# A change to a kernel

A Trainium2 kernel in raw Bass. Each change is traced through the code before it is run; then its result is given, and at the end why.

## The inputs

From the reference program:

~~~python
D_MODEL = 1024
BATCH = 1
SEQ = 1024
DEPTH = 2
DEC_BATCH = 8
DEC_SEQ = 8
PAST_LEN = 8192
PAGE_SIZE = 128
GLA_HEADS = 4
GLA_DK = 32
GLA_DV = 64
GLA_WIDTH = GLA_HEADS * GLA_DV
GLA_LOWRANK = 16
GLA_GATE_TAU = 16.0
GLA_CHUNK = 32
LRU_WIDTH = 256
LRU_BLOCKS = 4
LRU_BLOCK_W = LRU_WIDTH // LRU_BLOCKS
CONV_WIDTH = 4
LRU_C = 8.0
MLA_HEADS = 8
MLA_NOPE = 64
MLA_ROPE = 32
MLA_V = 64
MLA_WIDTH = MLA_HEADS * MLA_V
MLA_Q_LORA = 256
MLA_KV_LORA = 128
ROPE_THETA = 10000.0
ATTN_Q_BLOCK = 128
MIX_WIDTH = GLA_WIDTH + LRU_WIDTH + MLA_WIDTH
D_FF = -(-8 * D_MODEL // (3 * 256)) * 256
DEEPNORM_ALPHA = (2.0 * DEPTH) ** 0.25
DEEPNORM_BETA = (8.0 * DEPTH) ** -0.25
IN_SIZES = (GLA_HEADS * GLA_DK, GLA_HEADS * GLA_DK, GLA_WIDTH, GLA_WIDTH, GLA_LOWRANK,
            LRU_WIDTH, LRU_WIDTH, MLA_Q_LORA, MLA_KV_LORA, MLA_ROPE)
IN_COLS = sum(IN_SIZES)
kernel_name = 'hybrid_gla_rglru_mla_deepnorm_adaln_step'
~~~

The reference program's inputs, by name, type and shape:

~~~text
x_prompt: float32 [1, 1024, 1024]
x_sample: float32 [8, 8, 1024]
c_prompt: float32 [1, 1024]
c_sample: float32 [8, 1024]
state_gla: float32 [2, 8, 4, 32, 64]
state_lru: float32 [2, 8, 256]
state_conv: float32 [2, 8, 3, 256]
cache_ckv: float32 [2, 640, 128, 128]
cache_krope: float32 [2, 640, 128, 32]
page_table: int32 [8, 64]
ln_in_g: float32 [1024]
ln_in_b: float32 [1024]
w_ada: float32 [2, 1024, 6144]
b_ada: float32 [2, 6144]
w_in: float32 [2, 1024, 1712]
gla_w_gate: float32 [2, 16, 128]
gla_b_gate: float32 [2, 128]
gla_norm_g: float32 [2, 64]
lru_conv_w: float32 [2, 4, 256]
lru_conv_b: float32 [2, 256]
lru_w_a: float32 [2, 4, 64, 64]
lru_b_a: float32 [2, 256]
lru_w_x: float32 [2, 4, 64, 64]
lru_b_x: float32 [2, 256]
lru_lambda: float32 [2, 256]
mla_q_norm_g: float32 [2, 256]
mla_w_uq: float32 [2, 256, 8, 96]
mla_kv_norm_g: float32 [2, 128]
mla_w_uk: float32 [2, 128, 8, 64]
mla_w_uv: float32 [2, 128, 8, 64]
w_out: float32 [2, 1024, 1024]
ln1_g: float32 [2, 1024]
ln1_b: float32 [2, 1024]
ffn_w_gu: float32 [2, 1024, 5632]
ffn_w_down: float32 [2, 2816, 1024]
ln2_g: float32 [2, 1024]
ln2_b: float32 [2, 1024]
~~~

## The kernel

This version passes the check below. Parts that the changes do not touch are left out, as marked.

~~~python
from contextlib import ExitStack
import numpy as np
import concourse.bass as bass
from concourse import mybir
F32 = mybir.dt.float32
BF16 = mybir.dt.bfloat16
F32R = mybir.dt.float32r
I32 = mybir.dt.int32
ALU = mybir.AluOpType
ACT = mybir.ActivationFunctionType
AX = mybir.AxisListType
P = 128
D = 1024
KD = D // P
DEPTH = 2
assert DEPTH == 2
TP = 1024
SB, ST = 8, 8
TS = SB * ST
T = TP + TS
NBLK = 9
SMP = NBLK - 1
# ... lines 23 to 29 left out
H, NOPE, ROPE, VD = 8, 64, 32, 64
# ... lines 31 to 49 left out
C_CM, C_ONE, C_SM, C_RT, C_RC, C_CS, C_RM, C_SEL, C_II, C_N = 1164, 1292, 1420, 1932, 2220, 3308, 3820, 3828, 3837, 3901
# ... lines 51 to 92 left out
def build(nc, a, out, n_phys):
    ctx = ExitStack()
    with ctx:
        base0 = -(-nc.sbuf_base // 64) * 64
        def at(name, off, shape, dt=F32):
            return nc.alloc_sbuf_tensor_at(name, shape, dt, offset=base0 + off)[:]
# ... lines 99 to 102 left out
        CST = at("consts", o_c, [P, C_N])
# ... lines 104 to 120 left out
        o_small = o
# ... lines 122 to 137 left out
        PSUM = ctx.enter_context(nc.psum_tensor("psum", [P, 8, 512], F32))
        def bank(i, n=1):
            return PSUM[:, i:i + n, :].rearrange("p b x -> p (b x)")
# ... lines 141 to 144 left out
        def sem(name):
            s = held[-1].enter_context(nc.semaphore(name))
            taken.append(s.num)
            return s
# ... lines 149 to 178 left out
        LT_ORDER = (0, 1, 2, 3, 6, 7, 8, 4, 5)
# ... lines 180 to 186 left out
        def row_norm(name, y_row, g_row, b_row, added, yc):
# ... lines 188 to 210 left out
            def finish(dve, lk, blk):
                n = rows(LT_ORDER[blk])
                dve.wait_ge(st, blk + 1)
                dve.scalar_tensor_tensor(y_row(blk)[0:n], halves(ln_psum(blk)[0:n]), MV[0:n, blk % 2, 0:1],
                                         halves(g_row[0:n]), ALU.subtract, ALU.mult).then_inc(nm, 1)
# ... lines 216 to 218 left out
                dve.scalar_tensor_tensor(y_row(blk)[0:n], y_row(blk)[0:n], RS[0:n, blk % 2, :], halves(b_row[0:n]),
                                         ALU.mult, ALU.add).then_inc(yc, 1)
# ... lines 221 to 223 left out
        def group_norm(name, zr, g_col, b_col, sh, sc, added, rows_at, back_psum):
# ... lines 225 to 231 left out
            order = LT_ORDER if late else range(NBLK)
# ... lines 233 to 305 left out
            def samples(dve):
# ... lines 307 to 312 left out
                dve.tensor_tensor(hs, hs, bc(ADA[:, sh:sh + KD, 1:9], ST), ALU.add).then_inc(md[1], 1)
# ... lines 314 to 328 left out
        def modulate_samples(eng, done, sh, sc):
# ... lines 330 to 334 left out
            for c in range(KD):
                hs = HT[:, c, TP:T].rearrange("p (b t) -> p b t", b=SB)
                eng.tensor_tensor(hs, hs, bc(ADA[:, sh + c, 1:9], ST), ALU.add).then_inc(done, 1)
# ... lines 338 to 354 left out
        def ada_vectors(eng, done, ps, m_0, m_1):
            eng.tensor_tensor(ADA[:, m_0:m_1], ps[:, m_0 * 9:m_1 * 9].rearrange("p (m n) -> p m n", n=9),
                              bc(PRM[:, Q_ADA + m_0:Q_ADA + m_1], 9), ALU.add).then_inc(done, 1)
# ... lines 358 to 363 left out
        def of(name, at=None):
# ... lines 365 to 462 left out
        def stage_in():
# ... lines 464 to 490 left out
            s_xs, s_wg, s_li, s_out, s_g1, s_z, s_st, s_cv = (sem(x) for x in (
# ... lines 492 to 504 left out
            with nc.Block() as block:
                @block.sync
                def _(sp):
                    sp.dma_start(WAR, of("w_in_A")).then_inc(s_wa, 16)
                    if layer[0] == 0:
                        sp.dma_start(CST[:, P:C_SEL], a["consts"][:, P:C_SEL]).then_inc(s_rest, 16)
# ... lines 511 to 636 left out
                def _(act):
# ... lines 638 to 679 left out
                    def silu():
                        act.wait_ge(s_z, 1)
# ... lines 682 to 748 left out
                def _(dve):
                    def split(j):
                        dve.wait_ge(s_th, j + 1)
                        dve.tensor_tensor(WTL[j % 3].bitcast(F32R), WTR[j % 3], WTH[j % 3],
                                          ALU.subtract).then_inc(s_tl, 1)
# ... lines 754 to 778 left out
                    def gate_kept(g, x):
# ... lines 780 to 783 left out
                        dve.scalar_tensor_tensor(gb[0:n, b0 * P:b0 * P + w], bank(g % 8)[0:n, 0:w], 0.0,
                                                 gx[0:n, b0 * P:b0 * P + w], ALU.min, ALU.subtract).then_inc(s_ev[1], 1)
# ... lines 786 to 815 left out
                    def scan(c):
# ... lines 817 to 825 left out
                        dve.tensor_tensor_scan(XC[:, c], an, u, 0.0, ALU.mult, ALU.add).then_inc(s_h, 1)
# ... lines 827 to 833 left out
                    for k in range(k_0, KD):
                        dve.wait_ge(s_bh, k + 1 - k_0)
                        dve.tensor_tensor(WBL[:, k].bitcast(F32R), WBR[:, k], wbh(k), ALU.subtract).then_inc(s_bl, 1)
                        dve.wait_ge(s_hh, k + 1 - k_0)
                        dve.tensor_tensor(HIL[:, k].bitcast(F32R), HT[:, k], HIN[:, k], ALU.subtract).then_inc(s_hl, 1)
                    for k in range(KD):
                        dve.wait_ge(s_ah, k + 1)
                        dve.tensor_tensor(WAL[:, k].bitcast(F32R), WAR[:, k], WAH[:, k], ALU.subtract).then_inc(s_al, 1)
                    for g, (kind, i, n) in enumerate(items):
# ... lines 843 to 848 left out
                        if (kind, i) == ("A", 3):
                            if layer[0] == 0:
                                dve.wait_ge(s_rest, 16)
                                dve.tensor_copy(BC, CST[:, C_CM:C_CM + P])
# ... lines 853 to 868 left out
                    for b in range(SB if layer[0] == 0 else 0):
                        dve.tensor_scalar(IDX[:, b, 0:NCH], bc(PT[:, b], NCH), float(2 * NCH), None, ALU.mult)
                        lk(dve.tensor_scalar(IDX[:, b, NCH:NCH + 1], PT[:, b:b + 1], 2.0, None, ALU.mult))
                        lk(dve.tensor_tensor(IDX[:, b, :], IDX[:, b, :], IBASE, ALU.add))
                @block.gpsimd
                def _(pool):
# ... lines 875 to 881 left out
                    pool.memset(TOKA[TS:P, SMP, :], 0.0).then_inc(s_z, 1)
                    pool.wait_ge(s_z, 1)
# ... lines 884 to 920 left out
        assert o <= (end - 1024) // 32 * 32, (o, end)
# ... lines 922 to 926 left out
        def stage_gla():
            s_si, s_out, s_z, s_mx = sem("gla_states_in"), sem("gla_stored"), sem("gla_zeroed"), sem("lru_mixed")
# ... lines 929 to 931 left out
            s_oc, s_k2, s_n, s_sq, s_og, s_t, s_tc, s_td = (sem(x) for x in (
# ... lines 933 to 938 left out
            PARTS = [(0, 4), (4, 7), (7, NBLK)]
            turns = [(c, b0, b1) for b0, b1 in PARTS for c in range(2)]
            PER_STEP = ADA_PER_STEP[len(pairs)]
            assert sum(PER_STEP) == len(pairs)
# ... lines 943 to 948 left out
            with nc.Block() as block:
                @block.sync
                def _(sp):
# ... lines 952 to 954 left out
                    sp.wait_ge(s_s, SEQ.index(SMP) + 1)
# ... lines 956 to 960 left out
                def _(pool):
                    pool.memset(OG[TS:P, SMP, :], 0.0).then_inc(s_z, 1)
                    pool.wait_ge(s_z, 1)
                    pool.memset(QB, 0.0).then_inc(s_z, 1)
                    pool.memset(SR[:, 0, :], 0.0).then_inc(s_z, 1)
                    pool.memset(SBD, 0.0).then_inc(s_z, 1)
                    pool.wait_ge(s_mx, 2)
                    pool.memset(SBS, 0.0).then_inc(s_z, 1)
                @block.tensor
                def _(pe):
                    def cumulate(p):
# ... lines 972 to 977 left out
                        pe.matmul(ps[:, 0:2 * n], GB[0:n, blk, :], CST[0:n, cg:cg + 2 * n], start=True, stop=True)
                        pe.matmul(ps[0:n, 2 * P:3 * P], CST[0:n, cl:cl + n], GB[0:n, blk, :], start=True, stop=True)
                        pe.transpose(ps[0:n, 3 * P:4 * P], GKT[:, blk * P:blk * P + n], ident).then_inc(s_cum, 1)
                    def attend(p):
# ... lines 982 to 987 left out
                        def update(c):
                            b = slice(GC * c, GC * c + GC)
                            for h in range(H_GLA):
                                k = slice(DK * h, DK * h + DK)
# ... lines 992 to 1005 left out
                        for b in range(SB):
                            for h in range(H_GLA):
                                k = slice(DK * h, DK * h + DK)
# ... lines 1009 to 1011 left out
                    def output(p):
# ... lines 1013 to 1022 left out
                        for c in range(nch):
                            if blk < SMP:
                                b = slice(GC * c, GC * c + GC)
                                ins = pe.matmul(bank(3)[b, 0:256], Q2[:, p % 3, b], SBD[:, p % 2 * 4 + c, :],
                                                start=False, stop=True, skip_group_check=True)
                            else:
                                half, b = c % 2, SB // 2 * (c % 2) + c // 2
                                r = slice(32 * half, 32 * half + 32)
# ... lines 1031 to 1033 left out
                    def turn(g):
                        c, b0, b1 = turns[g]
                        for b in range(b0, b1):
                            n = rows(b)
                            ins = pe.transpose(bank(TURN_BANK[g])[:, (b - b0) * P:(b - b0) * P + n], OG[0:n, b, c * P:c * P + P],
                                               CST[0:n, C_ID:C_ID + n])
                        ins.then_inc(s_t, 1)
# ... lines 1041 to 1064 left out
                    for g in range(len(turns)):
                        pe.wait_ge(s_og, g // 2 + 1)
                        turn(g)
                def turned(eng, copy, g, done):
                    c, b0, b1 = turns[g]
                    w = min(b1 * P, T) - b0 * P
                    eng.wait_ge(s_t, g + 1)
                    copy(HT[:, c, b0 * P:b0 * P + w], bank(TURN_BANK[g])[:, 0:w]).then_inc(done, 1)
                @block.scalar
                def _(act):
                    def blocks_of(p):
                        blk = SEQ[p]
                        if p == 0:
                            act.wait_ge(s_z, 4)
                        if blk < SMP:
                            act.wait_ge(s_s, p + 1)
                        else:
                            act.wait_ge(s_si, 16)
                            act.wait_ge(s_z, 5)
                        if p >= 2:
                            act.wait_ge(s_o, p - 1)
                        for h in range(H_GLA):
                            k = slice(DK * h, DK * h + DK)
# ... lines 1088 to 1105 left out
                    def keep(p):
# ... lines 1107 to 1109 left out
                        if blk == SMP:
                            act.wait_ge(s_z, 1)
# ... lines 1112 to 1120 left out
                    for s in range(1, NBLK + 2):
# ... lines 1122 to 1134 left out
                        if s in RMS_AT:
                            rms(RMS_AT.index(s))
                    rms(2)
                    for g in range(1, len(turns), 2):
                        turned(act, act.copy, g, s_tc)
                @block.vector
                def _(dve):
                    lk = chain(dve, "gla_dve")
                    dve.memset(bank(6)[:, 0:256], 0.0).then_inc(s_az, 1)
                    def first(p):
# ... lines 1145 to 1156 left out
                        if blk == SMP:
                            lk(ins)
                            dve.tensor_tensor(Q2M, Q2[:, p % 3, 0:n].unsqueeze(1).to_broadcast([P, SB, TS]),
                                              CST[:, C_CS:C_CS + 512].rearrange("p (b t) -> p b t", b=SB), ALU.mult)
                            dve.tensor_tensor(K2M, K2[0:TS, p % 2, :].unsqueeze(1).to_broadcast([TS, SB, P]),
                                              bc(CST[0:TS, C_RM:C_RM + SB], P), ALU.mult).then_inc(s_k2, 1)
                    def second(p):
# ... lines 1164 to 1168 left out
                        for h in range(H_GLA):
                            b = slice(DK * h, DK * h + DK)
                            ins = dve.tensor_tensor(QB[b, p % 2, h, 0:n], GQT[b, t0:t0 + n], x[b, 4, 0:n], ALU.mult)
                        ins.then_inc(s_f, 1)
                    def mask(p):
# ... lines 1174 to 1177 left out
                        dve.tensor_tensor(AM[0:n, p % 2, :, 0:n],
                                          bank(2)[0:n, 0:H_GLA * n].rearrange("s (h t) -> s h t", h=H_GLA),
                                          CST[0:n, cm:cm + n].unsqueeze(1).to_broadcast([n, H_GLA, n]),
                                          ALU.mult).then_inc(s_am, 1)
                    def states(p):
# ... lines 1183 to 1185 left out
                        if blk == SMP:
# ... lines 1187 to 1189 left out
                            dve.tensor_tensor(SSC, SSC, bank(4).rearrange("p (b v) -> p b v", b=SB),
                                              ALU.add).then_inc(s_s, 1)
# ... lines 1192 to 1194 left out
                        for c in range(P // GC):
                            k = 4 * blk + c
                            ins = dve.scalar_tensor_tensor(SR[:, (k + 1) % 12, :], SR[:, k % 12, :],
                                                           x[:, ch * c + ch - 1:ch * c + ch],
                                                           bank(4 + c % 2)[:, DV * (c // 2):DV * (c // 2) + DV],
                                                           ALU.mult, ALU.add)
# ... lines 1201 to 1204 left out
                    def squares(i):
                        b0, b1 = PARTS[i]
                        dve.wait_ge(s_oc, max(SEQ.index(b) for b in range(b0, b1)) + 1)
                        x = GSQ[:, 0:b1 - b0, :]
                        if i == 2:
                            dve.wait_ge(s_z, 1)
                        lk(dve.tensor_tensor(x, OG[:, b0:b1], OG[:, b0:b1], ALU.mult))
                        dve.tensor_reduce(GS[:, H_GLA * b0:H_GLA * b1], x.rearrange("p b (h v) -> p (b h) v", h=H_GLA),
                                          AX.X, ALU.add).then_inc(s_n, 1)
# ... lines 1214 to 1222 left out
                    dve.wait_ge(s_z, 3)
                    first(0)
                    second(0)
                    for s in range(1, NBLK + 2):
# ... lines 1227 to 1232 left out
                        if s in MIXED_AT:
                            c = MIXED_AT.index(s)
# ... lines 1235 to 1244 left out
                    for g in range(0, len(turns), 2):
                        turned(dve, dve.tensor_copy, g, s_td)
# ... lines 1247 to 1254 left out
        HP = H // 2
# ... lines 1256 to 1258 left out
        assert o <= o_tokb, (o, o_tokb)
# ... lines 1260 to 1262 left out
        QT = at("qT", o, [P, 4, T]); o += up(4 * T * 4)
        KT = at("kT", o, [96, 4, TP]); o += up(4 * TP * 4)
        o_wuq = o
        WUQ = at("w_uq", o, [P, 2, H, P]); o += up(2 * H * P * 4)
        WUK1 = at("w_uk_1", o, [P, 4 * NOPE]); o += up(4 * NOPE * 4)
        assert o <= end, (o, end)
        PRL = at("probs_long", o_tokb, [P, 2, TP])
        PRS = at("probs_short", o_tokb + 2 * TP * 4, [P, 2, TP // 2])
# ... lines 1271 to 1288 stand in the diff
                "scores_in_psum", "max_ready", "probs_ready", "sum_inverted", "probs_scaled"))
            s_pt, s_pc, s_o, s_or = (sem(x) for x in ("probs_turned", "probsT_ready", "o_in_psum", "o_read"))
            s_sn, s_nc, s_pf = sem("scores_new_psum"), sem("scores_new_kept"), sem("first_pages_in")
            turns = [(kind, g, 0) for g in range(3) for kind in "kc"]
            turns += [("q", g, c) for g in range(3) for c in range(2)] + [("w", 0, 0), ("w", 1, 0)]
            t_act = [g for g, (kind, _, c) in enumerate(turns) if kind in "kw" or kind == "c" and g < 4]
            t_dve = [g for g in range(len(turns)) if g not in t_act]
            def turn_read(g):
                return (s_ta, t_act.index(g) + 1) if g in t_act else (s_td, t_dve.index(g) + 1)
# ... lines 1298 to 1301 left out
            NI, PER = len(items), 2 * SMP
            proj = [("k", 0, 0), ("k", 1, 0)] + [("q", n, f) for n in (2, 0, 1) for f in range(2)] + [("l", 0, 0), ("l", 0, 1)]
            AHEAD = 6
            NPJ = len(proj)
            order = [(hp, j) for hp in range(HP) for j in range(NPJ)]
# ... lines 1307 to 1309 left out
            for hp, at_items in SPREAD.items():
                for j, x in enumerate(at_items):
                    pj_at.setdefault((hp - 1) * PER + x, []).append((hp, j))
            v_at = {0: (0, 1), 1: (2, 3, 4), 2: (5, 6, 7)}
            on_dve = [i for i, (hp, j) in enumerate(order) if proj[j][0] in "kq"]
            on_pool = [i for i, (hp, j) in enumerate(order) if proj[j][0] == "q"]
# ... lines 1316 to 1327 left out
            with nc.Block() as block:
# ... lines 1329 to 1336 left out
                    sp.dma_start(of("kr_sample"), kr[0:TS, SMP, :]).then_inc(s_out, 16)
                    sp.dma_start(of("ckv_prompt").rearrange("(b p) l -> p b l", p=P), kv[:, 0:SMP]).then_inc(s_out, 16)
                    sp.dma_start(of("ckv_sample"), kv[0:TS, SMP, :]).then_inc(s_out, 16)
                    sp.wait_ge(s_out, 64)
                @block.gpsimd
                def _(pool):
                    lk = chain(pool, "mla_pool")
# ... lines 1344 to 1371 stand in the diff
                    page_rows(pool, 0).then_inc(s_pf, 16)
                    rope_rows(pool, 0).then_inc(s_pf, 16)
                    pool.wait_ge(s_pf, 32)
                @block.tensor
                def _(pe):
                    for g, (kind, i, c) in enumerate(turns):
# ... lines 1378 to 1384 stand in the diff
                                ins = pe.transpose(bank(g % 8)[0:NOPE, h * P:h * P + P],
                                                   (WUK0, WUK1)[i][:, h * NOPE:h * NOPE + NOPE], ident)
                        elif kind == "k":
                            for x, b in enumerate(blocks(i)):
                                ins = pe.transpose(bank(g % 8)[0:ROPE, x * P:x * P + rows(b)], KRN[0:rows(b), b, :],
                                                   CST[0:rows(b), C_ID:C_ID + rows(b)])
                        else:
                            lo = B_KV if kind == "c" else B_DQ + c * P
                            for x, b in enumerate(blocks(i)):
                                ins = pe.transpose(bank(g % 8)[:, x * P:x * P + rows(b)], TOKB[0:rows(b), b, lo:lo + P],
                                                   CST[0:rows(b), C_ID:C_ID + rows(b)])
                        ins.then_inc(s_t, 1)
                    pe.wait_ge(s_ta, len(t_act))
                    pe.wait_ge(s_td, len(t_dve))
                    pe.wait_ge(s_inq, 16)
                    def project(i):
                        hp, j = order[i]
                        kind, n, f = proj[j]
                        prev = before(i)
                        if prev is not None:
                            pe.wait_ge(s_pa, prev + 1)
                            if prev in on_dve:
                                pe.wait_ge(s_pd, on_dve.index(prev) + 1)
# ... lines 1408 to 1416 left out
                        else:
                            pe.wait_ge(s_pa, hp * NPJ + proj.index(("q", 2, f)) + 1)
                            pe.wait_ge(s_pd, hp * 8 + proj.index(("q", 2, f)) + 1)
                            pe.matmul(ps[:, 0:TS], WUKT[:, 2 * hp + f, :], QT[0:NOPE, 2 * (hp % 2) + f, TP:T],
                                      start=True, stop=False)
                            ins = pe.matmul(ps[:, 0:TS], WUKT[:, 2 * hp + f, :], QTL[0:NOPE, 2 * (hp % 2) + f, TP:T],
                                            start=False, stop=True)
                        ins.then_inc(s_pj, 1)
                    def scores(i):
                        hp, qb, f = items[i]
# ... lines 1427 to 1434 stand in the diff
                        pe.wait_ge(s_rp, hp * 6 + n - 2)
                        qs = slice(qb * P, qb * P + P)
                        qh, ql = (v[0:96, s, qs].bitcast(F32R) for v in (QT, QTL))
                        nk = (qb + 1) * P
                        for b in range(-(-nk // 512)):
                            w = min(512, nk - 512 * b)
                            last = 512 * b + w == nk
                            o_, wf = bank(2 * (i % 2) + b), max(w, 256)
                            kh, kl = (v[:, s, 512 * b:512 * b + wf].bitcast(F32R) for v in (KT, KTL))
# ... lines 1444 to 1471 left out
                    def v_rows(blk):
                        if blk == 0:
                            pe.wait_ge(s_inv, 16)
                        if blk == 2:
                            pe.wait_ge(s_pa, 5)
                            pe.wait_ge(s_pd, 5)
# ... lines 1478 to 1497 left out
                    pe.wait_ge(s_pa, len(order))
                    pe.wait_ge(s_z, 2 + H)
                    for b in range(SB):
                        pe.matmul(bank(7)[0:64, b * TS:b * TS + TS], QLAT[:, b].rearrange("p h t -> p (h t)"),
                                  CKT[:, TP:T], start=True, stop=False)
                        pe.matmul(bank(7)[0:64, b * TS:b * TS + TS], QRB[0:ROPE, b, 0].rearrange("p h t -> p (h t)"),
                                  KRT, start=False, stop=True).then_inc(s_sn, 1)
                def turned(eng, copy, g):
                    kind, i, c = turns[g]
                    eng.wait_ge(s_t, g + 1)
                    ps = bank(g % 8)
                    t0 = 4 * i * P
                    w = min(512, T - t0)
                    if kind == "w":
                        ins = copy(WUKT[:, 4 * i:4 * i + 4, :].rearrange("p h k -> p (h k)"), ps[0:NOPE, :])
# ... lines 1513 to 1519 stand in the diff
                        ins = copy(QNT[:, c, t0:t0 + w], ps[:, 0:w])
                    return ins
                def scores_item(i):
                    return (items[i][1] + 1) * P
                @block.scalar
                def _(act):
                    for g in t_act:
                        turned(act, act.copy, g).then_inc(s_ta, 1)
                    def read(i):
                        hp, j = order[i]
                        kind, n, f = proj[j]
                        act.wait_ge(s_pj, i + 1)
                        ps = bank(pbank(i))
                        if hp >= 2 and j == 0:
                            act.wait_ge(s_sc, (hp - 1) * PER)
                        if kind == "q":
                            t0, w = GROUPS[n]
                            ins = act.copy(QT[0:NOPE, 2 * (hp % 2) + f, t0:t0 + w].bitcast(F32R), ps[0:NOPE, 0:w])
                        elif kind == "k":
                            ins = act.copy(KT[0:NOPE, 2 * (hp % 2), n * 512:n * 512 + 512].bitcast(F32R), ps[0:NOPE, :])
# ... lines 1540 to 1547 left out
                    def scale(i):
                        act.wait_ge(s_rc, i + 1)
                        v = probs(i)[:, 0:scores_item(i)]
                        act.mul(v, v, SUMS[:, i % 4:i % 4 + 1]).then_inc(s_pn, 1)
# ... lines 1552 to 1557 left out
                    for i in range(NI):
# ... lines 1559 to 1564 left out
                        act.activation(probs(i)[:, 0:nk], bank(2 * (i % 2), 2)[:, 0:nk], ACT.Exp,
                                       bias=NM[:, i % 2:i % 2 + 1], accum_out=SUMS[:, i % 4:i % 4 + 1]).then_inc(s_ex, 1)
# ... lines 1567 to 1577 left out
                        keep(m)
                @block.vector
                def _(dve):
                    lk = chain(dve, "mla_dve")
                    dve.tensor_copy(CKS, TOKB[0:TS, SMP, B_KV:B_KV + L])
                    for g in t_dve:
                        turned(dve, dve.tensor_copy, g).then_inc(s_td, 1)
                        if g == 5:
# ... lines 1586 to 1593 stand in the diff
                        if kind == "l":
                            return
                        dve.wait_ge(s_pj, i + 1)
                        ps = bank(pbank(i))
                        if hp >= 2 and j == 0:
                            dve.wait_ge(s_sc, (hp - 1) * PER)
                        if kind == "k":
                            s, v = 2 * (hp % 2), slice(n * 512, n * 512 + 512)
                            lk(dve.tensor_copy(KT[0:NOPE, s + 1, v].bitcast(F32R), ps[NOPE:P, :]))
                            dve.tensor_tensor(KTL[0:NOPE, s + 1, v].bitcast(F32R), ps[NOPE:P, :], KT[0:NOPE, s + 1, v],
                                              ALU.subtract)
                            dve.wait_ge(s_pa, i + 1)
                            dve.tensor_tensor(KTL[0:NOPE, s, v].bitcast(F32R), ps[0:NOPE, :], KT[0:NOPE, s, v],
                                              ALU.subtract).then_inc(s_pd, 1)
# ... lines 1608 to 1619 stand in the diff
                    def maximum(i):
                        dve.wait_ge(s_sc, i + 1)
                        if i >= 2:
                            dve.wait_ge(s_ex, i - 1)
                        dve.tensor_reduce(NM[:, i % 2:i % 2 + 1], bank(2 * (i % 2), 2)[:, 0:scores_item(i)], AX.X,
                                          ALU.max, negate=True).then_inc(s_mx, 1)
                    def invert(i):
                        dve.wait_ge(s_ex, i + 1)
                        dve.reciprocal(SUMS[:, i % 4:i % 4 + 1], SUMS[:, i % 4:i % 4 + 1]).then_inc(s_rc, 1)
# ... lines 1629 to 1654 left out
                    dve.tensor_tensor(SNEW.rearrange("p b q -> p (b q)"), bank(7)[0:TS, :],
                                      CST[0:TS, C_SM:C_SM + 512], ALU.add).then_inc(s_nc, 1)
# ... lines 1657 to 1664 left out
        assert PAGES[0] + PW * 4 <= r2 + up(2 * T * 4)
        PK = [at(f"pages_kr_{i}", p, [P, KT_N * ROPE]) for i, p in enumerate((o_wuq, SHUT))]
        o += 5 * PW * 4
        K4 = [at("keysT_0", o, [P, TN, P])]; o += TN * P * 4
        assert o <= r2
# ... lines 1670 to 1677 left out
        assert o <= o_wuq, (o, o_wuq)
        o = o_small
# ... lines 1680 to 1687 left out
        assert o <= r1
# ... lines 1689 to 1700 left out
        def stage_mla_sample():
# ... lines 1702 to 1704 left out
            s_mx, s_al, s_ex, s_t, s_pa, s_pd = (sem(x) for x in (
# ... lines 1706 to 1720 left out
            s_rh, s_rl, s_qh, s_ql = (sem(x) for x in ("krT_rounded", "krT_rest", "q_rope_rounded", "q_rope_rest"))
            def kept(n):
                s, i = divmod(n, KG)
                if i in A_GROUPS:
                    return s_ka, 3 * s + A_GROUPS.index(i) + 1
# ... lines 1726 to 1730 left out
            with nc.Block() as block:
# ... lines 1732 to 1747 left out
                def _(pool):
# ... lines 1749 to 1762 left out
                    lk(pool.tensor_scalar(IDX[:, :, 0:NCH], IDX[:, :, 0:NCH], float(2 * NCH * n_phys), None, ALU.add))
                    pool.tensor_scalar(IDX[:, :, NCH:NCH + 1], IDX[:, :, NCH:NCH + 1], float(2 * n_phys), None, ALU.add)
                @block.tensor
                def _(pe):
# ... lines 1767 to 1780 left out
                    def scores(s):
# ... lines 1782 to 1787 left out
                        for i, (q, k) in enumerate(((QRH, R4H), (QRL, R4H), (QRH, R4L))):
                            for y in range(2):
                                r = slice(64 * y, 64 * y + 64)
# ... lines 1791 to 1799 left out
                    def turn(s):
                        pe.wait_ge(s_ex, s + 1)
                        if s:
                            pe.wait_ge(s_pd, s)
                            pe.wait_ge(s_pa, s)
                        for y in range(2):
                            for i in range(4):
                                ins = pe.transpose(bank(5 + y)[:, i * P:i * P + P], PD[:, s % 2, y, i * P:i * P + P], ident)
                            ins.then_inc(s_t, 1)
                    def values(s):
                        pe.wait_ge(s_pd, s + 1)
# ... lines 1811 to 1820 left out
                    def new_turned():
                        pe.wait_ge(s_ne, 1)
                        for b in range(SB):
                            ins = pe.transpose(bank(7)[0:TS, b * TS:b * TS + TS], SN2[:, b, :], CST[0:TS, C_ID:C_ID + TS])
# ... lines 1825 to 1830 left out
                    def folded(b):
                        return pe.matmul(bank(0)[:, b * 64:b * 64 + 64], ACC[:, b, :], CST[:, C_II:C_II + 64],
# ... lines 1833 to 1853 left out
                    pe.transpose(bank(1)[:, 0:SB], HMX[:, 2, :], CST[0:SB, C_ID:C_ID + SB]).then_inc(s_fp, 1)
                    pe.wait_ge(s_f, 2)
                    pe.matmul(bank(2)[0:64, 0:SB], CST[:, C_II:C_II + 64], FND[:, 1, :], start=True, stop=True)
                    pe.matmul(bank(2)[64:P, 0:SB], CST[:, C_II:C_II + 64], FND[:, 1, :], start=True,
# ... lines 1858 to 1876 left out
                def probs_turned(eng, copy, s, y, done):
                    eng.wait_ge(s_t, 2 * s + y + 1)
# ... lines 1879 to 1882 left out
                def _(act):
# ... lines 1884 to 1895 left out
                    for s in range(NS):
# ... lines 1897 to 1903 left out
                        if s >= 2:
                            act.wait_ge(s_t, 2 * (s - 1))
# ... lines 1906 to 1922 left out
                def _(dve):
                    lk = chain(dve, "dec_dve")
                    def new_start():
# ... lines 1926 to 1928 left out
                        dve.tensor_tensor(SN2, SNEW, bc(NMR[0:TS, :, 0], TS), ALU.subtract).then_inc(s_nx, 1)
                        dve.wait_ge(s_nx, 1)
                        lk(dve.tensor_scalar(NMR[0:TS, :, 0], NMR[0:TS, :, 0], -1.0, None, ALU.mult))
                    def new_probs():
                        dve.memset(ACC[64:P], 0.0)
                        dve.wait_ge(s_ne, 1)
                        dve.tensor_reduce(LTD[0:TS, :], SN2, AX.X, ALU.add)
# ... lines 1936 to 1947 left out
                    def sum_up(s):
                        b = s // NCH
                        dve.wait_ge(s_ex, s + 1)
                        return dve.scalar_tensor_tensor(LTD[:, b:b + 1], LTD[:, b:b + 1], ALR[:, s:s + 1], LSP[:, s:s + 1],
                                                        ALU.mult, ALU.add)
                    def accumulate(s):
                        b = s // NCH
                        dve.wait_ge(s_v, s + 1)
                        dve.scalar_tensor_tensor(ACC[:, b, :], ACC[:, b, :], ALR[:, s:s + 1],
                                                 bank(7)[:, (s % 2) * L:(s % 2) * L + L], ALU.mult, ALU.add).then_inc(s_acc, 1)
                        dve.wait_ge(s_acc, s + 1)
                    def rope_rest(s):
# ... lines 1960 to 1962 left out
                        dve.tensor_tensor(R4L[:, s % 2, :].bitcast(F32R), bank(KG * s % 3), R4H[:, s % 2, :],
                                          ALU.subtract).then_inc(s_rl, 1)
                    new_start()
                    dve.wait_ge(s_qh, 1)
                    dve.tensor_tensor(QRL.bitcast(F32R), QRB, QRH, ALU.subtract).then_inc(s_ql, 1)
# ... lines 1968 to 1970 left out
                    for s in range(NS - 1):
# ... lines 1972 to 1979 left out
                        probs_turned(dve, dve.tensor_copy, s, 0, s_pd)
# ... lines 1981 to 1986 left out
                    dve.tensor_tensor(HMX[:, 2].rearrange("p (f q) -> p f q", f=2),
                                      HMX[:, 1, 0:64].unsqueeze(1).to_broadcast([SB, 2, 64]),
                                      HMX[:, 0].rearrange("p (f q) -> p f q", f=2), ALU.subtract).then_inc(s_f, 1)
# ... lines 1990 to 1992 left out
                    probs_turned(dve, dve.tensor_copy, NS - 1, 0, s_pd)
# ... lines 1994 to 2001 left out
                    dve.tensor_tensor(MXL[:, 0].bitcast(F32R), HT[:, 0], MXH[:, 0], ALU.subtract)
# ... lines 2003 to 2005 left out
                    dve.tensor_tensor(wo(0)[1].bitcast(F32R), wo(0)[0], wo_hi(0), ALU.subtract)
# ... lines 2007 to 2126 left out
        def stage_out_ffn():
# ... lines 2128 to 2158 left out
            with nc.Block() as block:
# ... lines 2160 to 2501 left out
                def _(dve):
# ... lines 2503 to 2528 left out
                    def form_rest(pb, p):
                        i = ORDER[pb][p]
                        dve.wait_ge(s_fh, 7 * pb + p + 1)
                        dve.tensor_tensor(form_lo(pb, i).bitcast(F32R), form_raw(pb, i), form_hi(pb, i),
                                          ALU.subtract).then_inc(s_fl, 1)
# ... lines 2534 to 2547 left out
                    def w_rest(j, n):
# ... lines 2549 to 2553 left out
                        dve.tensor_tensor(wg(WGL, m, i, n).bitcast(F32R), wg(WGR, m, i, n), WGH[:, r:r + n],
                                          ALU.subtract).then_inc(s_wl, n)
                    def down_rest(q, c):
                        g, n = KD * q + c, PAIRS[q][1] - PAIRS[q][0]
                        dve.wait_ge(s_dh, g + 1)
                        dve.tensor_tensor(WDL[:, g % NW, 0:n].bitcast(F32R), WDR[:, g % NW, 0:n], WDH[:, g % NW, 0:n],
                                          ALU.subtract).then_inc(s_dl, 1)
                    def tail_rest(h):
                        v = slice(4 * h, 4 * h + 4)
                        dve.wait_ge(s_dh, KD * (NQ - 1) + h + 1)
                        dve.tensor_tensor(WLL[:, v].bitcast(F32R), WLR[:, v], WLH[:, v], ALU.subtract).then_inc(s_dl, 1)
                    def act_rest(m, h):
# ... lines 2566 to 2568 left out
                        dve.tensor_tensor(UL[:, f, v].bitcast(F32R), UR[:, f, v], UH[:, f, v],
                                          ALU.subtract).then_inc(s_ul, 1)
                    def acts_rest(m):
# ... lines 2572 to 2574 left out
                        dve.tensor_tensor(UL[:, f, v].bitcast(F32R), UR[:, f, v], UH[:, f, v], ALU.subtract).then_inc(s_ul, 2)
# ... lines 2576 to 2580 left out
                    def step(m, i):
# ... lines 2582 to 2591 left out
                        if i == 1:
# ... lines 2593 to 2595 left out
                            dve.tensor_tensor(u2, p, u1, ALU.add).then_inc(s_u2, 1)
                            if m > m0:
                                acts_rest(m - 1)
                        if i == 2:
                            dve.wait_ge(s_u2, m + 1)
                            dve.tensor_tensor(u3, p, u2, ALU.add).then_inc(s_u3, 1)
                        if i == 3:
                            dve.wait_ge(s_u3, m + 1)
                            dve.tensor_tensor(UTS[:, 2:4, 0:w], p.unsqueeze(1).to_broadcast([P, 2, w]), UTS[:, 1:4:2, 0:w],
                                              ALU.add).then_inc(s_c22, 1)
                        if i == 4:
                            dve.tensor_tensor(u1, p, u1, ALU.add).then_inc(s_c11, 1)
                        if i == 5:
                            dve.wait_ge(s_c22, m + 1)
                            dve.tensor_tensor(u3, p, u3, ALU.add).then_inc(s_c21, 1)
                        if i == 6:
                            dve.wait_ge(s_c22, m + 1)
                            dve.tensor_tensor(u2, p, u2, ALU.add).then_inc(s_c12, 1)
# ... lines 2614 to 2713 left out
                    for k in range(1, KD):
                        dve.wait_ge(s_xh, k)
                        dve.tensor_tensor(MXL[:, k].bitcast(F32R), HT[:, k], MXH[:, k], ALU.subtract).then_inc(s_xl, 1)
                        dve.wait_ge(s_oh, k)
                        dve.tensor_tensor(wo(k)[1].bitcast(F32R), wo(k)[0], wo_hi(k), ALU.subtract).then_inc(s_ol, 1)
# ... lines 2719 to 2779 left out
        def stage_start():
# ... lines 2781 to 2784 left out
            s_eps, s_cv, s_cp, s_ct, s_z = (sem(x) for x in (
# ... lines 2786 to 2811 left out
            with nc.Block() as block:
                @block.sync
                def _(sp):
                    sp.dma_start(CROW, a["c_rows"]).then_inc(s_cr, 16)
                    sp.dma_start(CST[:, 0:P], a["consts"][:, 0:P]).then_inc(s_id, 16)
# ... lines 2817 to 2820 left out
                    sp.dma_start(CST[:, C_SEL:C_N], a["consts"][:, C_SEL:C_N]).then_inc(s_sel, 16)
# ... lines 2822 to 2877 left out
                def _(pe):
# ... lines 2879 to 2884 left out
                    pe.wait_ge(s_z, 1)
# ... lines 2886 to 2918 left out
                def _(dve):
# ... lines 2920 to 2922 left out
                    dve.memset(bank(0, NA1), 0.0).then_inc(s_z, 1)
# ... lines 2924 to 2956 left out
                    for j in range(NA1):
# ... lines 2958 to 2965 left out
                        dve.tensor_scalar(ADA[:, sc], ADA[:, sc], 1.0, 1.0 / ALPHA, ALU.add, ALU.mult).then_inc(s_add, 1)
# ... lines 2967 to 2973 left out
                        dve.tensor_tensor(hs, hs, bc(ADA[:, sh, 1:9], ST), ALU.add).then_inc(pm, 1)
# ... lines 2975 to 3072 left out
~~~

## The check

Each version is built for the chip and then run in the instruction-level simulator with its race detector on. The run must end, and the outputs must be finite and agree with the reference within bounds. A version can fail by a data race, a semaphore race, a deadlock, NaN or inf, wrong values, a read of memory that it has not written, or a refusal by the build. The simulator fills memory that was never written with NaN and refuses most reads of bytes that still belong to an earlier tile.

## Change 1, to the kernel above

~~~diff
--- before.py
+++ after.py
@@ -1271,18 +1271,17 @@
         assert 3 * TP * 4 <= r2 - o_tokb
         WUKT = at("w_ukT", o_ht + 7 * T * 4, [NOPE, H, P])
         assert H * P <= T
-        RTMP = at("rope_tmp", o_small, [P, 384])
-        NM = at("mla_neg_max", o_small + 1536, [P, 2])
-        SUMS = at("mla_sums", o_small + 1568, [P, 4])
-        RSUM = at("rope_sum", o_small + 2048, [P, 384])
+        RSUM = at("rope_sum", o_small, [P, 2, 384])
+        NM = at("mla_neg_max", o_small + 3072, [P, 2])
+        SUMS = at("mla_sums", o_small + 3104, [P, 4])
         QTL = at("qT_lo", o_xt, [P, 4, T])
         KTL = at("kT_lo", o_xt + 4 * T * 4, [96, 4, TP])
-        assert 2048 + 1536 <= KD * P * 4 and 4 * T + 4 * TP <= KD * T
+        assert 4 * T + 4 * TP <= KD * T
         def stage_mla_prompt():
             s_inw, s_inv, s_inq = sem("w_uk_in"), sem("w_uv_in"), sem("w_uq_in")
             s_out, s_z = sem("mla_rows_stored"), sem("mla_zeroed")
-            s_t, s_ta, s_td, s_kx, s_kl = (sem(x) for x in (
-                "mla_turned", "mla_turn_read_act", "mla_turn_read_dve", "krT_spread", "krT_rest"))
+            s_t, s_ta, s_td, s_kx, s_kl, s_rs = (sem(x) for x in (
+                "mla_turned", "mla_turn_read_act", "mla_turn_read_dve", "krT_spread", "krT_rest", "rope_summed"))
             s_v, s_va, s_vd = sem("v_in_psum"), sem("v_read_act"), sem("v_read_dve")
             s_pj, s_pa, s_pd, s_rp = (sem(x) for x in ("head_proj", "head_read_act", "head_read_dve", "rope_added"))
             s_sc, s_mx, s_ex, s_rc, s_pn = (sem(x) for x in (
@@ -1344,28 +1343,28 @@
                     pool.memset(QRB, 0.0).then_inc(s_z, 2)
                     pool.wait_ge(s_z, 2)
                     pool.wait_ge(*turn_read(turns.index(("k", 1, 0))))
-                    pool.wait_ge(s_kl, 2)
-                    for x in range(1, 4):
-                        lk(pool.tensor_copy(KT[64:96, x, :].bitcast(F32R), KT[64:96, 0, :]))
-                        pool.tensor_copy(KTL[64:96, x, :].bitcast(F32R), KTL[64:96, 0, :]).then_inc(s_kx, 1)
+                    pool.wait_ge(s_kl, 4)
                     for n, i in enumerate(on_pool):
                         hp, j = order[i]
                         _, g, f = proj[j]
                         t0, w = GROUPS[g]
                         s, h = 2 * (hp % 2) + f, 2 * hp + f
-                        pool.wait_ge(s_pd, on_dve.index(i) + 1)
-                        lk(pool.tensor_tensor(RSUM[64:96, 0:w], RSUM[64:96, 0:w], RTMP[64:96, 0:w], ALU.add))
+                        pool.wait_ge(s_rs, n + 1)
+                        lk(pool.tensor_copy(QT[64:96, s, t0:t0 + w].bitcast(F32R), RSUM[64:96, n % 2, 0:w]))
+                        pool.tensor_tensor(QTL[64:96, s, t0:t0 + w].bitcast(F32R), RSUM[64:96, n % 2, 0:w],
+                                           QT[64:96, s, t0:t0 + w], ALU.subtract).then_inc(s_rp, 1)
                         if g == 2:
                             for q in range(4):
                                 ins = pool.tensor_copy(QRB[32 * q:32 * q + 32, :, q % 2, h, :],
-                                                       RSUM[64:96, TP - t0:w].rearrange("p (b t) -> p b t", b=SB))
+                                                       RSUM[64:96, n % 2, TP - t0:w].rearrange("p (b t) -> p b t", b=SB))
                                 if q < 3:
                                     lk(ins)
                             ins.then_inc(s_z, 1)
-                            pool.wait_ge(s_z, 3 + h)
-                        lk(pool.tensor_copy(QT[64:96, s, t0:t0 + w].bitcast(F32R), RSUM[64:96, 0:w]))
-                        pool.tensor_tensor(QTL[64:96, s, t0:t0 + w].bitcast(F32R), RSUM[64:96, 0:w],
-                                           QT[64:96, s, t0:t0 + w], ALU.subtract).then_inc(s_rp, 1)
+                        if n == 5:
+                            for x in range(2, 4):
+                                pool.tensor_copy(KT[64:96, x, :].bitcast(F32R), KT[64:96, 0, :])
+                                lk(pool.tensor_copy(KTL[64:96, x, :].bitcast(F32R), KTL[64:96, 0, :]))
+                            pool.sem_inc(s_kx, 1)
                     pool.wait_ge(s_pj, max(i for i, (hp, j) in enumerate(order) if proj[j][0] == "q") + 1)
                     pool.wait_ge(s_rp, len(on_pool))
                     pool.wait_ge(s_z, 2 + len([i for i in on_pool if proj[order[i][1]][1] == 2]))
@@ -1378,7 +1377,7 @@
                         if g >= 8:
                             pe.wait_ge(*turn_read(g - 8))
                             if turns[g - 8][0] == "k" and turns[g - 8][1] < 2:
-                                pe.wait_ge(s_kl, turns[g - 8][1] + 1)
+                                pe.wait_ge(s_kl, 2 * turns[g - 8][1] + 2)
                         if kind == "w":
                             pe.wait_ge(s_inw, 32)
                             for h in range(4):
@@ -1427,8 +1426,10 @@
                         s = 2 * (hp % 2) + f
                         if i >= 2:
                             pe.wait_ge(s_ex, i - 1)
-                        if i in (0, PER):
-                            pe.wait_ge(s_kx, (1, 3)[i > 0])
+                        if i == 0:
+                            pe.wait_ge(s_kl, 4)
+                        if i == PER:
+                            pe.wait_ge(s_kx, 1)
                         n = proj.index(("q", qb // 3, f)) + 1
                         pe.wait_ge(s_pa, hp * NPJ + n)
                         pe.wait_ge(s_pd, hp * 8 + n)
@@ -1513,7 +1514,8 @@
                     elif kind == "k" and i == 2:
                         ins = copy(KRT, ps[0:ROPE, 0:w])
                     elif kind == "k":
-                        ins = copy(KT[64:96, 0, t0:t0 + w].bitcast(F32R), ps[0:ROPE, 0:w])
+                        copy(KT[64:96, 0, t0:t0 + w].bitcast(F32R), ps[0:ROPE, 0:w])
+                        ins = copy(KT[64:96, 1, t0:t0 + w].bitcast(F32R), ps[0:ROPE, 0:w])
                     elif kind == "c":
                         ins = copy(CKT[:, t0:t0 + w], ps[:, 0:w])
                     else:
@@ -1586,8 +1588,10 @@
                             for i in range(2):
                                 x = turns.index(("k", i, 0))
                                 dve.wait_ge(*turn_read(x))
-                                v = (slice(64, 96), 0, slice(512 * i, 512 * i + 512))
-                                dve.tensor_tensor(KTL[v].bitcast(F32R), bank(x)[0:ROPE, :], KT[v], ALU.subtract).then_inc(s_kl, 1)
+                                for f in range(2):
+                                    v = (slice(64, 96), f, slice(512 * i, 512 * i + 512))
+                                    dve.tensor_tensor(KTL[v].bitcast(F32R), bank(x)[0:ROPE, :], KT[v],
+                                                      ALU.subtract).then_inc(s_kl, 1)
                     def read(i):
                         hp, j = order[i]
                         kind, n, f = proj[j]
@@ -1608,12 +1612,15 @@
                             return
                         t0, w = GROUPS[n]
                         s, x = 2 * (hp % 2) + f, on_pool.index(i)
-                        if x:
-                            dve.wait_ge(s_rp, x)
-                        dve.tensor_tensor(RSUM[64:96, 0:w], ps[64:96, 0:w],
-                                          CST[64:96, C_RC + t0:C_RC + t0 + w], ALU.mult)
-                        dve.tensor_tensor(RTMP[64:96, 0:w], ps[96:128, 0:w],
-                                          CST[96:128, C_RC + t0:C_RC + t0 + w], ALU.mult)
+                        if x >= 2:
+                            dve.wait_ge(s_rp, x - 1)
+                            hp_2, j_2 = order[on_pool[x - 2]]
+                            if proj[j_2][1] == 2:
+                                dve.wait_ge(s_z, 3 + 2 * hp_2 + proj[j_2][2])
+                        v = RSUM[64:96, x % 2, 0:w]
+                        dve.tensor_tensor(v, ps[64:96, 0:w], CST[64:96, C_RC + t0:C_RC + t0 + w], ALU.mult)
+                        lk(dve.tensor_tensor(ps[64:96, 0:w], ps[96:128, 0:w], CST[96:128, C_RC + t0:C_RC + t0 + w], ALU.mult))
+                        dve.tensor_tensor(v, v, ps[64:96, 0:w], ALU.add).then_inc(s_rs, 1)
                         dve.wait_ge(s_pa, i + 1)
                         dve.tensor_tensor(QTL[0:NOPE, s, t0:t0 + w].bitcast(F32R), ps[0:NOPE, 0:w],
                                           QT[0:NOPE, s, t0:t0 + w], ALU.subtract).then_inc(s_pd, 1)
~~~

### Trace

1. The diff, hunk by hunk.
- Hunk 1: `RTMP` goes. `RSUM` becomes `[P, 2, 384]` at `o_small`. `NM` moves to +3072 and `SUMS` to +3104. New semaphore `s_rs`.
- Hunk 2 (Pool): waits `s_kl` 4 instead of 2. The sum leaves Pool. Pool waits `s_rs`, writes `QT`/`QTL` rows 64:96 before the `QRB` copies, drops `wait_ge(s_z, 3 + h)`, and spreads `KT`/`KTL` slots 2, 3 at n == 5 with `sem_inc(s_kx, 1)`.
- Hunk 3 (PE turns): `s_kl` wait becomes 2i + 2.
- Hunk 4 (PE scores): i == 0 waits `s_kl` 4; i == PER waits `s_kx` 1.
- Hunk 5 (`turned`): "k" turns 0 and 1 are copied into `KT` slots 0 and 1.
- Hunk 6 (DVE): `KTL` slots 0 and 1, four increments of `s_kl`.
- Hunk 7 (DVE `read`): waits `s_rp` x − 1 and `s_z`; the second product is written into PSUM `ps[64:96]`; the sum goes to `RSUM[:, x % 2]` and increments `s_rs`.

2. Space. `RSUM` takes 2·384·4 = 3072 bytes, `NM` 3072..3080, `SUMS` 3104..3120. The old layout reached 2048 + 1536 = 3584, so the new one lies inside it without overlap.

3. Counts. `proj` has 10 entries: k at j = 0, 1; q at j = 2..7 as (2,0), (2,1), (0,0), (0,1), (1,0), (1,1); l at 8, 9. `on_pool` has 24 items, 6 per hp. PER = 16.
- `s_kl` reaches 2 after turn ("k",0) and 4 after ("k",1). Those turns are g = 0 and g = 2. PE at g = 8 waits 2 and at g = 10 waits 4, matching.
- DVE raises all four after g == 5, which needs only turns 0..5 and ACT's reads. No cycle.
- `s_rs` rises once per q item, and Pool waits n + 1.
- `s_z`: the memset gives 2, then one per g == 2 item in order h = 0..7, so head h brings it to 3 + h. DVE waits `3 + 2 * hp_2 + f`, the same value; the final 2 + H = 10 holds.

4. Reuse of `RSUM` slots. Does DVE overwrite a slot that Pool still reads?
- x = 0, 1: no earlier reader.
- x = 2 (slot 0): `s_rp` ≥ 1 covers item 0's subtract, and the copy before it is linked by `lk`. Item 0 has g = 2, so `s_z` ≥ 3 covers the `QRB` copies that now follow `s_rp`.
- x = 8: `s_rp` ≥ 7 and `s_z` ≥ 5 (hp 1, f 0).
- x = 23: `s_rp` ≥ 22; item 21 is g = 0, so no `s_z` wait is needed.
The slots are released in time on each trip.

5. `KT`/`KTL` rope rows.
- ACT writes slot 0, then slot 1, with `s_ta` on the second. The ScalarE queue is strict FIFO, and the two writes are disjoint. Both turns are in `t_act`.
- DVE reads both after `turn_read(x)`. Its inputs are PSUM from partition 0 and SBUF from 64, as before.
- Pool reads slot 0 after `turn_read(("k",1,0))` and `s_kl` 4. PE reads slots 0, 1 after `s_kl` 4.
- Slots 2, 3 are first read at i == PER, after `s_kx`. `sem_inc` follows the `lk` on the last `KTL` copy, and earlier copies use the same partitions, hence the same cores in FIFO order. The body of `chain` is left out.
- n == 5 belongs to hp 0, and scores(0) does not wait on `s_kx`, so nothing blocks.

6. Legality of the new DVE operands. Each instruction has one PSUM tensor input, and the write to `ps[64:96]` is fp32. The add takes `v` (SBUF, 64) and `ps[64:96]`. All are permitted.

7. Same-engine order on DVE. The add reads `v`, written two instructions earlier, and `ps[64:96]`, written by the `lk` instruction. The link waits on the second product, which follows the first in the FIFO queue, so the read-after-write pairs are covered. One pair has no semaphore: the first multiply reads `ps[64:96, 0:w]` and the next instruction overwrites it. Both stream the same columns in queue order. Whether the detector counts this read-then-write pair is not shown; it stays a lesser suspicion.

8. The new PSUM write against ScalarE. Both engines start on the same signal:
- ACT: `act.wait_ge(s_pj, i + 1)`, then `act.copy(QT[0:NOPE, ...], ps[0:NOPE, 0:w])`.
- DVE: `dve.wait_ge(s_pj, i + 1)`, then the multiplies. `dve.wait_ge(s_pa, i + 1)` comes only after the add.
For i = 2 (x = 0), DVE now writes bank `pbank(2)` while ACT may be reading it, with nothing ordering the two. Before, DVE only read there. ACT covers partitions 0..63 (quadrants 0, 1); DVE writes 64..95 (quadrant 2) and reads 64..127. The Trainium skill, "PSUM — Partial Sum Buffer", states that collisions are per bank and 32-partition quadrant, and that different quadrants of one bank ran clean for these engine pairs. The bytes and quadrants are disjoint, so this pair closes. The "k" items show the same split by design: DVE touches `ps[NOPE:P]` before `s_pa`, and `ps[0:NOPE]` after it.

9. The PSUM write against the next matmul. `project` waits `s_pa` prev + 1 and `s_pd` for prev. `s_pd` rides on the `QTL` subtract, the last DVE instruction of the item, behind the linked write and the add. The matmul lines for "q" are left out. The printed "l" group opens with `start=True`, which overwrites whatever DVE left. Some lines of the bank's other users are left out; they relied on the same `s_pd` for the earlier reads.

10. Removed waits.
- Pool no longer waits `s_pd`. In each item it reads only `RSUM` (covered by `s_rs`) and its own `QT` rows; the `KT`/`KTL` reads at n == 5 are those of step 5.
- Reuse of `QT[64:96, s]` at hp ≥ 2: DVE waits `s_sc` ≥ (hp − 1)·16 at j == 0, before raising `s_rs` for that hp, so Pool inherits the order. At n = 12 this is `s_sc` ≥ 16.
- The removed `s_z` wait followed the `QRB` copies' reads of `RSUM`; step 4 shows that DVE now waits `s_z` for them.
- `s_rp` now fires before the `QRB` copies, but PE reads `QRB` only after `s_z` ≥ 10.
- The `QRB` copies read `RSUM` written by DVE, under `s_rs`.
Each removed wait has a replacement.

11. Values. The sum is ps[64:96]·C[64:96] + ps[96:128]·C[96:128], as before, in fp32. The first product is taken before the overwrite. Slots 1..3 receive the same data as slot 0.

12. Weighing. Counts, slots and values agree, and no cycle appears. The riskiest new access is the DVE write into `ps[64:96, 0:w]`. Against ACT it is closed by `ps[0:NOPE, 0:w]` lying in other quadrants, against the add by `lk`, and against PE by the `s_pd` wait in `project`. What remains is the unlinked read-then-write of step 7, which rests on queue order alone, and the `sem_inc` of step 5. The forecast is a pass, with a data race as the likeliest alternative.

Verdict before the run: it passes the check (chance of passing: 60 in 100).

### Result

The version failed with a data race.

~~~text
RaceCondition: Single-core race (core 0)
WRITE(psum) without proper synchronization with prior op READ(psum) which is DVE instruction #384, but this WRITE is only synchronized with DVE instructions through #381.
Prior Instruction I-5862 : DVE TensorTensor wait:S[head_proj]>=3 out=[dt.float32@rope_sum_157_set+49152:[[768, 32], [1, 320]]] in=[dt.float32@psum_set+263168:[[4096, 32], [1, 320]], dt.float32@consts_51_set+252652:[[3901, 32], [1, 320]]] op=AluOpType.mult 
Current Instruction I-5863 : DVE TensorTensor out=[dt.float32@psum_set+263168:[[4096, 32], [1, 320]]] in=[dt.float32@psum_set+394240:[[4096, 32], [1, 320]], dt.float32@consts_51_set+377484:[[3901, 32], [1, 320]]] op=AluOpType.mult  update:S[mla_dve]++1
~~~

## Trying a fix

Step 7 found it. Prior I-5862, DVE #384, is the first multiply reading `ps[64:96, 0:w]`; I-5863, which raises `mla_dve`, overwrites those columns while synchronized only through #381. Queue order alone is insufficient; this repair waits for the read's completion before the write.

~~~diff
--- before.py
+++ after.py
@@ -1619,5 +1619,5 @@
                                 dve.wait_ge(s_z, 3 + 2 * hp_2 + proj[j_2][2])
                         v = RSUM[64:96, x % 2, 0:w]
-                        dve.tensor_tensor(v, ps[64:96, 0:w], CST[64:96, C_RC + t0:C_RC + t0 + w], ALU.mult)
+                        lk(dve.tensor_tensor(v, ps[64:96, 0:w], CST[64:96, C_RC + t0:C_RC + t0 + w], ALU.mult))
                         lk(dve.tensor_tensor(ps[64:96, 0:w], ps[96:128, 0:w], CST[96:128, C_RC + t0:C_RC + t0 + w], ALU.mult))
                         dve.tensor_tensor(v, v, ps[64:96, 0:w], ALU.add).then_inc(s_rs, 1)
~~~

The link makes the second multiply wait for the first, closing the read-then-write pair; the add stays linked behind both. No count that another engine waits on changes, and no space is used. The body of `chain` is left out, but it is likely the same increment and wait used on the next line. The remaining risk is a hidden fault in the later Pool spread with `sem_inc(s_kx, 1)` or in the moved `s_z` waits; both trace cleanly. Chance of passing: 86 in 100.

The patched version passed the check.

The run confirms that waiting after the first multiply satisfies the race detector; the patched version was not run on a chip. The patch cures the fault and keeps the product in PSUM, the two `RSUM` slots and the Pool work. The forecast guessed at the left-out body of `chain`. `sem_inc(s_kx, 1)` and the moved `s_z` waits passed too, though no run tested them alone.

## Why change 1 failed

The deciding rule comes from the message: a write needs proper synchronization with an earlier read of the same bytes, also where both are DVE instructions. Before the change the second product went to `RTMP`, so nothing on DVE overwrote `ps[64:96]` between its read and `s_pd`.

Harm on a chip is unsettled (not run). The Trainium skill, "VectorE: DVE Perf Modes", measures stale reads after a write between unlinked DVE instructions, which is the opposite order of accesses. The same page also gives a model in which a Vector instruction starts only when all earlier ones have finished, if its PSUM input starts in another quadrant than the last PSUM input read. The first multiply reads PSUM from partition 64 and the second from 96, so by that model the chip holds the second one back even without the link. The race detector does not count that as an order.

The trace in hindsight. Step 7 found the pair and let it go: "Both stream the same columns in queue order. Whether the detector counts this read-then-write pair is not shown; it stays a lesser suspicion." No printed line closes it. Step 12 called this write the riskiest access, closed it against ACT, the add and PE, admitted that the pair "rests on queue order alone", and still forecast a pass. An unclosed pair called for a forecast of a data race. Step 11's "The first product is taken before the overwrite" states as fact the same order, which no wait provided.

The patched version links the multiply that writes `v` as well, so its pass does not test step 7's claim that the link also covers `v`. Step 5's worry about `sem_inc` did not come true, since the patched version keeps that line and passes. The counts in steps 2 to 4 recount correctly.

To carry over. When a change lets a later instruction on the same engine overwrite an operand's bytes, check that a wait or an explicit drain which covers the completion of the earlier read comes before the new write. A link placed on the writing instruction orders only what follows it.
